# Last modulation section moved into the row-wise lane; weight-split low parts shared between VectorE and GpSimd

A Trainium2 kernel in Tile, reviewed for correctness before it was run.

## The reference

~~~python
import jax, jax.numpy as jnp
from jax import lax
import numpy as np
D_MODEL = 1024
BATCH = 1
SEQ = 256
DEPTH = 2
GRID_W = 64
CTX_LEN = 256
BRANCH_WIDTH = 512
N_BRANCH = 3
LRU_WIDTH = BRANCH_WIDTH
LRU_BLOCKS = 8
LRU_BLOCK = LRU_WIDTH // LRU_BLOCKS
LRU_C = 8.0
CONV_W = 4
CONV_LEFT = 2
HG_HEADS = 4
HG_DK = 128
HG_DV = BRANCH_WIDTH // HG_HEADS
HG_QK = HG_HEADS * HG_DK
HG_WIDTH = HG_HEADS * HG_DV
HG_CHUNK = 64
NA_HEADS = 8
NA_DH = BRANCH_WIDTH // NA_HEADS
NA_WIDTH = NA_HEADS * NA_DH
WIN_R = 8
WIN_C = 16
ROPE_BASE = 10000.0
MASK_VALUE = -1e30
D_FF = 4 * D_MODEL
EPS = 1e-6
PROJ_SIZES = (LRU_WIDTH, LRU_WIDTH, HG_QK, 2 * HG_QK, HG_WIDTH, HG_WIDTH, 3 * NA_WIDTH, N_BRANCH * D_MODEL)
D_IN = sum(PROJ_SIZES)
kernel_name = 'hybrid_rglru_hgrn2_natten_dit_block'
F32 = jnp.float32
def rms_norm(x, g):
    x32 = x.astype(F32)
    y = x32 * lax.rsqrt(jnp.mean(jnp.square(x32), axis=-1, keepdims=True) + EPS)
    return (y * g.astype(F32)).astype(x.dtype)
def modulation(cond, w, b):
    m = (jax.nn.silu(cond) @ w + b)[..., None, :]
    return jnp.split(m, 6, axis=-1)
def split_projection(p):
    idx = np.cumsum(PROJ_SIZES)[:-1].tolist()
    return jnp.split(p, idx, axis=-1)
def centred_depthwise_conv(x, w, b):
    T = x.shape[1]
    xp = jnp.pad(x, ((0, 0), (CONV_LEFT, CONV_W - 1 - CONV_LEFT), (0, 0)))
    out = b
    for j in range(CONV_W):
        out = out + xp[:, j:j + T] * w[j]
    return out
def _lin_combine(left, right):
    a_l, b_l = left
    a_r, b_r = right
    return a_l * a_r, a_r * b_l + b_r
def linear_scan(a, b, h0, reverse):
    a_cum, h = lax.associative_scan(_lin_combine, (a, b), reverse=reverse, axis=1)
    if h0 is not None:
        h = h + a_cum * h0[:, None]
    return h
def rglru_branch(x_in, gate_in, conv_w, conv_b, wa, ba, wx, bx, lam, h0):
    B, T, _ = x_in.shape
    xc = centred_depthwise_conv(x_in, conv_w, conv_b).astype(F32)
    xb = xc.reshape(B, T, LRU_BLOCKS, LRU_BLOCK)
    r = jax.nn.sigmoid(jnp.einsum('btni,dnio->dbtno', xb, wa.astype(F32)).reshape(2, B, T, LRU_WIDTH) + ba.astype(F32)[:, None, None])
    i = jax.nn.sigmoid(jnp.einsum('btni,dnio->dbtno', xb, wx.astype(F32)).reshape(2, B, T, LRU_WIDTH) + bx.astype(F32)[:, None, None])
    log_a = -LRU_C * r * jax.nn.softplus(-lam.astype(F32))[:, None, None]
    a = jnp.exp(log_a)
    b = jnp.sqrt(-jnp.expm1(2.0 * log_a)) * (i * xc[None])
    h0f, h0b = (None, None) if h0 is None else (h0[0], h0[1])
    hf = linear_scan(a[0], b[0], h0f, False)
    hb = linear_scan(a[1], b[1], h0b, True)
    y = ((hf + hb) * jax.nn.gelu(gate_in.astype(F32))).astype(x_in.dtype)
    return y, jnp.stack([hf[:, -1], hb[:, 0]])
def gated_linear_chunks(q, k, v, g, s0):
    B, T, H, _ = q.shape
    n = T // HG_CHUNK
    def chunks(t):
        return t.reshape(B, n, HG_CHUNK, H, t.shape[-1]).transpose(1, 0, 3, 2, 4)
    qc, kc, vc = chunks(q), chunks(k), chunks(v)
    bc = jnp.cumsum(chunks(g), axis=3)
    incl = jnp.tril(jnp.ones((HG_CHUNK, HG_CHUNK), dtype=bool))
    def step(S, inp):
        qi, ki, vi, bi = inp
        diff = bi[:, :, :, None, :] - bi[:, :, None, :, :]
        decay = jnp.where(incl[:, :, None], jnp.exp(jnp.minimum(diff, 0.0)), 0.0)
        att = jnp.einsum('bhtd,bhsd,bhtsd->bhts', qi, ki, decay)
        o = att @ vi + jnp.einsum('bhtd,bhde->bhte', qi * jnp.exp(bi), S)
        b_last = bi[:, :, -1:, :]
        S = jnp.exp(b_last[:, :, 0, :, None]) * S + jnp.einsum('bhsd,bhse->bhde', ki * jnp.exp(b_last - bi), vi)
        return S, o
    s_fin, o = lax.scan(step, s0, (qc, kc, vc, bc))
    return o.transpose(1, 0, 3, 2, 4).reshape(B, T, H, -1), s_fin
def hgrn2_direction(q, f_raw, v, lb, s0, reverse):
    f = lb + (1.0 - lb) * jax.nn.sigmoid(f_raw)
    g = jnp.log(f)
    k = 1.0 - f
    if reverse:
        q, k, v, g = (jnp.flip(t, axis=1) for t in (q, k, v, g))
    o, s = gated_linear_chunks(q, k, v, g, s0)
    if reverse:
        o = jnp.flip(o, axis=1)
    return o, s
def hgrn2_branch(q_raw, f_raw, i_raw, og_raw, lb, norm_g, s0):
    B, T, _ = q_raw.shape
    q = jax.nn.silu(q_raw.astype(F32)).reshape(B, T, HG_HEADS, HG_DK)
    f = f_raw.astype(F32).reshape(B, T, 2, HG_HEADS, HG_DK)
    v = i_raw.astype(F32).reshape(B, T, HG_HEADS, HG_DV)
    lbh = lb.reshape(2, HG_HEADS, HG_DK)
    if s0 is None:
        s0 = jnp.zeros((2, B, HG_HEADS, HG_DK, HG_DV), F32)
    o_f, s_f = hgrn2_direction(q, f[:, :, 0], v, lbh[0], s0[0], False)
    o_b, s_b = hgrn2_direction(q, f[:, :, 1], v, lbh[1], s0[1], True)
    o = rms_norm(o_f + o_b, norm_g) * jax.nn.sigmoid(og_raw.astype(F32).reshape(B, T, HG_HEADS, HG_DV))
    return o.reshape(B, T, HG_WIDTH).astype(q_raw.dtype), jnp.stack([s_f, s_b])
def na_heads(qkv, q_g, k_g):
    B, T, _ = qkv.shape
    qkv = qkv.reshape(B, T, 3, NA_HEADS, NA_DH)
    return rms_norm(qkv[:, :, 0], q_g), rms_norm(qkv[:, :, 1], k_g), qkv[:, :, 2]
def axial_rope(x):
    T, dh = x.shape[1], x.shape[-1]
    half = dh // 2
    nf = half // 2
    t = jnp.arange(T)
    inv_freq = ROPE_BASE ** (-jnp.arange(nf, dtype=F32) / nf)
    def rotate(xh, pos):
        ang = pos.astype(F32)[:, None] * inv_freq
        cos = jnp.cos(ang)[None, :, None, :]
        sin = jnp.sin(ang)[None, :, None, :]
        x1 = xh[..., :nf].astype(F32)
        x2 = xh[..., nf:].astype(F32)
        return jnp.concatenate([x1 * cos - x2 * sin, x2 * cos + x1 * sin], axis=-1)
    out = jnp.concatenate([rotate(x[..., :half], t // GRID_W), rotate(x[..., half:], t % GRID_W)], axis=-1)
    return out.astype(x.dtype)
def neighbourhood_attention(q, k, v, q_plain, k_ctx, v_ctx, rpb):
    B, T, H, dh = q.shape
    rows = T // GRID_W
    wr = min(WIN_R, rows)
    scale = dh ** -0.5
    r = jnp.arange(rows)
    key_rows = jnp.clip(r - wr // 2, 0, rows - wr)[:, None] + jnp.arange(wr)
    col = jnp.arange(GRID_W)
    c_start = jnp.clip(col - WIN_C // 2, 0, GRID_W - WIN_C)
    col_ok = (col[None, :] >= c_start[:, None]) & (col[None, :] < c_start[:, None] + WIN_C)
    d_row = key_rows - r[:, None] + (WIN_R - 1)
    d_col = jnp.clip(col[None, :] - col[:, None], -(WIN_C - 1), WIN_C - 1) + (WIN_C - 1)
    bias = rpb.astype(F32)[:, d_row[:, None, :, None], d_col[None, :, None, :]]
    qg = q.reshape(B, rows, GRID_W, H, dh)
    kg = k.reshape(B, rows, GRID_W, H, dh)[:, key_rows]
    vg = v.reshape(B, rows, GRID_W, H, dh)[:, key_rows]
    s_loc = jnp.einsum('brqhd,brwchd->bhrqwc', qg, kg).astype(F32) * scale + bias[None]
    s_loc = jnp.where(col_ok[:, None, :], s_loc, MASK_VALUE)
    s_ctx = jnp.einsum('brqhd,blhd->bhrql', q_plain.reshape(B, rows, GRID_W, H, dh), k_ctx).astype(F32) * scale
    n_loc = wr * GRID_W
    s = jnp.concatenate([s_loc.reshape(B, H, rows, GRID_W, n_loc), s_ctx], axis=-1)
    p = jax.nn.softmax(s, axis=-1).astype(v.dtype)
    p_loc = p[..., :n_loc].reshape(B, H, rows, GRID_W, wr, GRID_W)
    p_ctx = p[..., n_loc:]
    o = jnp.einsum('bhrqwc,brwchd->brqhd', p_loc, vg) + jnp.einsum('bhrql,blhd->brqhd', p_ctx, v_ctx)
    return o.reshape(B, T, H * dh)
def context_attention(q, k, v):
    B, L, H, dh = q.shape
    s = jnp.einsum('bqhd,bkhd->bhqk', q, k).astype(F32) * dh ** -0.5
    p = jax.nn.softmax(s, axis=-1).astype(v.dtype)
    return jnp.einsum('bhqk,bkhd->bqhd', p, v).reshape(B, L, H * dh)
def merge_branches(ya, yb, yc, gate_raw, w_branch, w_out):
    ys = jnp.stack([ya, yb, yc], axis=-2)
    proj = jnp.einsum('btnw,nwd->btnd', ys, w_branch)
    g = jax.nn.sigmoid(gate_raw.reshape(gate_raw.shape[:-1] + (N_BRANCH, D_MODEL)))
    return jnp.sum(g * proj, axis=-2) @ w_out
def sq_relu_ffn(u, w1, w2):
    return jnp.square(jax.nn.relu(u @ w1)) @ w2
def setup_inputs(seed: int = 0) -> dict:
    key = jax.random.key(seed)
    ks = jax.random.split(key, 26)
    def nrm(k, shape, s):
        return jax.random.normal(k, shape, F32) * s
    a0 = jax.random.uniform(ks[15], (DEPTH, 2, LRU_WIDTH), F32, 0.9, 0.999)
    root = a0 ** (1.0 / LRU_C)
    lru_lambda = jnp.log(root) - jnp.log1p(-root)
    return {
        'x': nrm(ks[0], (BATCH, SEQ, D_MODEL), 1.0),
        'c': nrm(ks[1], (BATCH, D_MODEL), 1.0),
        'ctx': nrm(ks[2], (BATCH, CTX_LEN, D_MODEL), 1.0),
        'c_ctx': nrm(ks[3], (D_MODEL,), 1.0),
        'ada_w': nrm(ks[4], (DEPTH, D_MODEL, 6 * D_MODEL), 0.5 * D_MODEL ** -0.5),
        'ada_b': nrm(ks[5], (DEPTH, 6 * D_MODEL), 0.02),
        'norm1_g': 1.0 + nrm(ks[6], (DEPTH, D_MODEL), 0.02),
        'norm2_g': 1.0 + nrm(ks[7], (DEPTH, D_MODEL), 0.02),
        'w_in': nrm(ks[8], (DEPTH, D_MODEL, D_IN), D_MODEL ** -0.5),
        'conv_w': nrm(ks[9], (DEPTH, CONV_W, LRU_WIDTH), CONV_W ** -0.5),
        'conv_b': nrm(ks[10], (DEPTH, LRU_WIDTH), 0.02),
        'lru_wa': nrm(ks[11], (DEPTH, 2, LRU_BLOCKS, LRU_BLOCK, LRU_BLOCK), LRU_BLOCK ** -0.5),
        'lru_ba': nrm(ks[12], (DEPTH, 2, LRU_WIDTH), 0.02),
        'lru_wx': nrm(ks[13], (DEPTH, 2, LRU_BLOCKS, LRU_BLOCK, LRU_BLOCK), LRU_BLOCK ** -0.5),
        'lru_bx': nrm(ks[14], (DEPTH, 2, LRU_WIDTH), 0.02),
        'lru_lambda': lru_lambda,
        'hg_lb_logits': nrm(ks[16], (2, DEPTH, HG_QK), 0.1),
        'hg_norm_g': 1.0 + nrm(ks[17], (DEPTH, HG_DV), 0.02),
        'na_q_norm_g': 1.0 + nrm(ks[18], (DEPTH, NA_DH), 0.02),
        'na_k_norm_g': 1.0 + nrm(ks[19], (DEPTH, NA_DH), 0.02),
        'na_rpb': nrm(ks[20], (DEPTH, NA_HEADS, 2 * WIN_R - 1, 2 * WIN_C - 1), 0.1),
        'w_branch': nrm(ks[21], (DEPTH, N_BRANCH, BRANCH_WIDTH, D_MODEL), BRANCH_WIDTH ** -0.5),
        'w_out': nrm(ks[22], (DEPTH, D_MODEL, D_MODEL), D_MODEL ** -0.5),
        'ffn_w1': nrm(ks[23], (DEPTH, D_MODEL, D_FF), D_MODEL ** -0.5),
        'ffn_w2': nrm(ks[24], (DEPTH, D_FF, D_MODEL), D_FF ** -0.5),
    }
def reference(x, c, ctx, c_ctx, ada_w, ada_b, norm1_g, norm2_g, w_in, conv_w, conv_b,
              lru_wa, lru_ba, lru_wx, lru_bx, lru_lambda, hg_lb_logits, hg_norm_g,
              na_q_norm_g, na_k_norm_g, na_rpb, w_branch, w_out, ffn_w1, ffn_w2):
    lb_soft = jax.nn.softmax(hg_lb_logits.astype(F32), axis=1)
    lower_bounds = jnp.cumsum(lb_soft, axis=1) - lb_soft[:, :1]
    h, hc = x, ctx
    for l in range(DEPTH):
        ctx_needed = l < DEPTH - 1
        sh1, sc1, gt1, sh2, sc2, gt2 = modulation(c, ada_w[l], ada_b[l])
        sh1c, sc1c, gt1c, sh2c, sc2c, gt2c = modulation(c_ctx, ada_w[l], ada_b[l])
        u = rms_norm(h, norm1_g[l]) * (1.0 + sc1) + sh1
        uc = rms_norm(hc, norm1_g[l]) * (1.0 + sc1c) + sh1c
        a_x, a_g, b_q, b_f, b_i, b_o, c_qkv, m_g = split_projection(u @ w_in[l])
        a_xc, a_gc, b_qc, b_fc, b_ic, b_oc, c_qkvc, m_gc = split_projection(uc @ w_in[l])
        lru_p = (conv_w[l], conv_b[l], lru_wa[l], lru_ba[l], lru_wx[l], lru_bx[l], lru_lambda[l])
        ya_c, lru_state = rglru_branch(a_xc, a_gc, *lru_p, None)
        ya, _ = rglru_branch(a_x, a_g, *lru_p, lru_state)
        lb = lower_bounds[:, l]
        yb_c, hg_state = hgrn2_branch(b_qc, b_fc, b_ic, b_oc, lb, hg_norm_g[l], None)
        yb, _ = hgrn2_branch(b_q, b_f, b_i, b_o, lb, hg_norm_g[l], hg_state)
        q_c, k_c, v_c = na_heads(c_qkvc, na_q_norm_g[l], na_k_norm_g[l])
        q_l, k_l, v_l = na_heads(c_qkv, na_q_norm_g[l], na_k_norm_g[l])
        yc = neighbourhood_attention(axial_rope(q_l), axial_rope(k_l), v_l, q_l, k_c, v_c, na_rpb[l])
        h = h + gt1 * merge_branches(ya, yb, yc, m_g, w_branch[l], w_out[l])
        h = h + gt2 * sq_relu_ffn(rms_norm(h, norm2_g[l]) * (1.0 + sc2) + sh2, ffn_w1[l], ffn_w2[l])
        if ctx_needed:
            yc_c = context_attention(q_c, k_c, v_c)
            hc = hc + gt1c * merge_branches(ya_c, yb_c, yc_c, m_gc, w_branch[l], w_out[l])
            hc = hc + gt2c * sq_relu_ffn(rms_norm(hc, norm2_g[l]) * (1.0 + sc2c) + sh2c, ffn_w1[l], ffn_w2[l])
    return h
_drawn_inputs = setup_inputs
def setup_inputs(seed=0):
    import zlib
    import numpy as np
    out = dict(_drawn_inputs(seed))
    spreads = {}
    factors = {'norm1_g': 4.786,
     'norm2_g': 4.712,
     'lru_ba': 30.378,
     'lru_bx': 22.491,
     'hg_lb_logits': 64.0,
     'hg_norm_g': 64.0,
     'na_q_norm_g': 24.288,
     'na_k_norm_g': 23.277,
     'na_rpb': 36.054,
     'conv_b': 2.839}
    for name, (base, spread) in spreads.items():
        noise = np.random.default_rng([zlib.crc32(name.encode()), seed]).standard_normal(out[name].shape)
        drawn = base * np.exp(spread * noise) if base else spread * noise
        out[name] = __import__('jax').numpy.asarray(drawn.astype(out[name].dtype))
    for name, factor in factors.items():
        out[name] = (out[name] * factor).astype(out[name].dtype)
    return out
~~~

## The kernel before

This version passed the check below.

Parts that the change does not touch are left out, as marked.

~~~python
from collections import deque
from contextlib import ExitStack
import numpy as np
import concourse.bass as bass
import concourse.tile as tile
from concourse import mybir
from concourse._compat import with_exitstack
F32 = mybir.dt.float32
F32R = mybir.dt.float32r
BF16 = mybir.dt.bfloat16
I32 = mybir.dt.int32
U8 = mybir.dt.uint8
AF = mybir.ActivationFunctionType
ALU = mybir.AluOpType
AX = mybir.AxisListType
P = 128
D = 1024
KD = D // P
TL = 256
T2 = 512
DEPTH = 2
EPS = 1e-6
NPIECE = 148
HB = 64
NLEV = 6
BRANCH_ORDER = (1, 0, 2)
MERGE = {
    0: "0gggggggppgpp 1ggpggpggpggp 2ggpggpggpggp",
    1: "0gggggggg 1gggggggg 2gg 0pppp 1pppp 2gggggg 2pppp",
}
ROW_SECTIONS = ((0, 2), (0, 3), (0, 4), (0, 5), (1, 0), (1, 1), (1, 2), (1, 3), (1, 4))
LAST_SECTION = (1, 5)
MIX_ORDER = ("tok", "ff", "fb", "hq", "ax", "ag", "og")
TOK_UNITS = ((0, 0), (1, 0), (0, 1), (1, 1), (0, 2), (1, 2), (0, 3), (1, 3), (2, 0), (2, 1), (3, 0), (2, 2), (3, 1), (2, 3), (3, 2), (3, 3))
CAPACITY, LIMIT, ROOT, MOST, DELAY = 1.35, 3.0, 1, 4, 3
N2, N4 = 25, 13
SPACING = {"H": 1, "A": 1, "L": 2, "N": 1, "X": 4}
PRM = {}
_o = 0
for _n, _w in (
    ("g1", 8), ("g2", 8), ("ada_b", 48), ("conv_w", 16), ("conv_b", 4), ("ba", 8), ("bx", 8),
    ("lam", 8), ("lbl", 16), ("hgg", 1), ("qg", 1), ("kg", 1),
):
    PRM[_n] = (_o, _w)
    _o += _w
NPRM = _o
NMOD = 64
# ... lines 48 to 57 left out
def piece_index():
    idx, n = {}, 0
    def add(key):
        nonlocal n
        idx[key] = n
        n += 1
    for j in range(4):
        for nm in MIX_ORDER:
            for key in mix_keys(nm, j):
                add(key)
    for _, br, what, i in merge_order(0):
        add((what, br, i))
# ... lines 70 to 79 left out
PIECE = piece_index()
class Piece:
    def __init__(self, keys, body, pre=None):
        self.keys, self.body, self.pre = keys, body, pre
class Lanes:
    def __init__(self):
        self.lanes, self.next, self.now, self.load = {}, {}, 0, 0.0
    def start(self, lane, steps):
        self.lanes.setdefault(lane, deque()).append(steps)
        self.next.setdefault(lane, 0)
    def step(self, lane):
        q = self.lanes.get(lane)
        while q:
            try:
                cost, more = next(q[0]) or (0.0, 0)
                self.load += cost
                self.next[lane] = self.now + max(SPACING[lane], self.load / CAPACITY + 1) + more
                return True
            except StopIteration:
                q.popleft()
        return False
    def tick(self):
        self.now += 1
        self.load = max(0.0, self.load - CAPACITY)
        n = 0
        for lane in sorted(self.lanes, key=lambda x: (x != "H", self.next[x])):
            if lane == "X" and self.lanes.get("N"):
                continue
            if self.next[lane] <= self.now and (self.load <= LIMIT or lane in "NX") and self.step(lane):
                n += 1
                if n == MOST:
                    break
    def flush(self, *lanes):
        for lane in lanes:
            while self.step(lane):
                pass
class State:
    pass
@with_exitstack
def hybrid_kernel(
    ctx: ExitStack, tc: tile.TileContext, xT, cT, wpack, ada0w, adaw, lastw, prm, lruw, biasd, consts, cs, gfr, masks, out
):
    nc = tc.nc
    pool = lambda name, bufs=1, **kw: ctx.enter_context(tc.tile_pool(name=name, bufs=bufs, **kw))
    cpool = pool("const")
    wpool = pool("w")
    big = pool("big")
    ps = pool("ps", space=bass.MemoryType.PSUM)
    PSUM_BUFS = {"acc": 2, "H": 2, "A": 2, "AV": 1, "L": 1}
    wk = pool("work")
    def scr(name):
        return two_k(name)
    def two_k(name, dt=F32):
        return wk.tile([P, T2], dt, tag="t2", name=name, bufs=N2)
    def four_k(name, shape=(2, T2), dt=F32):
        return wk.tile([P] + list(shape), dt, tag="t4", name=name, bufs=N4)
    def psum(tag, name):
        return ps.tile([P, T2], F32, tag=tag, name=name, bufs=PSUM_BUFS[tag])
    turn = [0]
    def acc4(name):
        turn[0] += 1
        return psum(("acc", "H")[turn[0] % 2], name)
    con = cpool.tile([P, P + 1], F32, name="con")
    sel = cpool.tile([P, 10], F32, name="sel")
    cst = cpool.tile([P, 2, 2, 64], F32, name="cst")
    gf = [cpool.tile([P, 4, 64], F32, name=f"gf{l}") for l in range(DEPTH)]
    ctab = cpool.tile([P, 2, 2, 2, 2, 64], F32, name="ctab")
    msk = cpool.tile([P, NLEV, HB], U8, name="msk")
    idh = cpool.tile([P, HB], F32, name="idh")
    cond = cpool.tile([P, KD, 2], F32, name="cond")
    cs32 = cpool.tile([P, KD, 32], F32, name="cs32")
    epst = cpool.tile([P, 2], F32, name="epst")
    prn = [cpool.tile([P, NMOD], F32, name=f"prn{l}") for l in range(DEPTH)]
    prb = cpool.tile([P, DEPTH, NPRM - NMOD], F32, name="prb")
    h = big.tile([P, KD, T2], F32, name="h")
    ident, ones = con[:, :P], con[:, P:]
    lbs, s8, hb, hg4, qg8 = [], [], [], [], []
    def par(l, nm):
        o, w = PRM[nm]
        return prn[l][:, o:o + w] if o < NMOD else prb[:, l, o - NMOD:o - NMOD + w]
    def arriving(l, key):
        raw = wpool.tile([P, 1024], F32, tag="raw", name="raw", bufs=3)
        nc.sync.dma_start(out=raw, in_=wpack[l * NPIECE + PIECE[key]])
        return raw
    def weights(l, key, raw=None, eng=nc.vector):
        cols = {"tok": 4 * P, "proj": 2 * P}.get(key[0], P)
        raw = arriving(l, key) if raw is None else raw
        lo = wpool.tile([P, 1024], F32R, tag="wlo", name="wlo", bufs=4)
        hi = wpool.tile([P, 1024], F32R, tag="whi", name="whi", bufs=4)
        split(hi, lo, raw, eng=eng)
        v = lambda t: t.rearrange("p (k c) -> p k c", c=cols)
        return v(hi), v(lo)
    def split(hi, lo, src, scale=None, eng=nc.vector):
        if scale is None:
            nc.scalar.copy(hi, src)
            eng.tensor_tensor(out=lo, in0=src, in1=hi.bitcast(F32), op=ALU.subtract)
        else:
            nc.scalar.mul(hi, src, scale)
            nc.vector.scalar_tensor_tensor(
                out=lo, in0=src, scalar=scale, in1=hi.bitcast(F32), op0=ALU.mult, op1=ALU.subtract
            )
    def mm3(dst, w, x, nk, c0, c1):
# ... lines 182 to 236 left out
    def layer_scalars():
        lg = par(0, "lbl").rearrange("p (d l h) -> p d l h", d=2, l=DEPTH)
        mx = cpool.tile([P, 2, 4], F32, name="lbmx")
        nc.vector.tensor_max(mx, lg[:, :, 0, :], lg[:, :, 1, :])
        e = cpool.tile([P, 2, DEPTH, 4], F32, name="lbe")
# ... lines 242 to 244 left out
        sm = cpool.tile([P, 2, 4], F32, name="lbsm")
# ... lines 246 to 249 left out
        cum = cpool.tile([P, 2, 4], F32, name="lbcum")
        for l in range(DEPTH):
            lb = cpool.tile([P, 2, 2, 4], F32, name=f"lb{l}")
# ... lines 253 to 261 left out
        small = lambda nm, w=8: cpool.tile([P, DEPTH, w], F32, name=nm)
# ... lines 263 to 285 left out
        for l in range(DEPTH):
            s8.append((sa[:, l], sb[:, l]))
            hb.append((ha[:, l], hx[:, l]))
            hg4.append(g4[:, l])
            qg8.append(g8[:, l])
    def rope_tables(l):
        for sc in range(2):
            for i, qk in enumerate((1, 0)):
                g = gf[l][:, 2 * sc + qk, :]
                for hd in range(2):
                    for tt in range(2):
                        nc.gpsimd.tensor_tensor(out=ctab[:, sc, tt, i, hd, :], in0=cst[:, sc, tt, :], in1=g, op=ALU.mult)
    mod = [cpool.tile([P, 3, 2, 16], F32, name=f"mod{l}") for l in range(DEPTH)]
    def modulation_rows():
        crow = [four_k("crow", (D,)) for _ in range(2)]
        for s in range(2):
            for half in range(2):
                p_ = spread(cs32[:, 4 * half:4 * half + 4, s], 4, "H")
                nc.scalar.copy(crow[s][:, half * T2:(half + 1) * T2], p_)
                yield
        raws = deque()
        def load(l, section, k):
            raw = four_k("arow", (D,))
            nc.sync.dma_start(out=raw, in_=adaw[ROW_SECTIONS.index((l, section)) * KD + k])
            raws.append(raw)
        todo = [(l, section, k) for l, section in ROW_SECTIONS for k in range(KD)]
        load(*todo[0])
        for i, (l, section, k) in enumerate(todo):
            if i + 1 < len(todo):
                load(*todo[i + 1])
            raw = raws.popleft()
            junk = wk.tile([P, D], BF16, tag="t2", name="junk", bufs=N2)
            for s in range(2):
                nc.vector.tensor_tensor_reduce(
                    out=junk, in0=raw, in1=crow[s], scale=1.0, scalar=0.0, op0=ALU.mult, op1=ALU.add,
                    accum_out=section_of(l, section, s)[:, k:k + 1],
                )
            if k == KD - 1:
                b = par(l, "ada_b")[:, section * 8:section * 8 + 8]
                md = mod[l][:, section // 2, :, (section % 2) * 8:(section % 2) * 8 + 8]
                nc.vector.tensor_tensor(
                    out=md, in0=md, in1=bass.AP(tensor=b.tensor, offset=b.offset, ap=[list(b.ap[0]), [0, 2], [1, 8]]), op=ALU.add
                )
                known.add((l, section))
            yield 2.4, 1 if l or section == 5 else 0
    def last_modulation():
        l, section = LAST_SECTION
        raws = []
        for k in range(KD):
            raws.append(four_k("araw", (4, TL)))
            nc.sync.dma_start(out=raws[k], in_=lastw[k].rearrange("p (a b) -> p a b", b=TL))
            yield
        pa = psum("AV", "ada")
        for k in range(KD):
            for g in range(4):
                nc.tensor.matmul(
                    pa[32 * g:32 * g + 32, :TL], lhsT=cs32[:, k, :], rhs=raws[k][:, g], start=(k == 0), stop=(k == KD - 1)
                )
            yield
        sb = scr("adasb")[:, :TL]
        nc.vector.tensor_copy(sb, pa[:, :TL])
        yield 0.4, 2
        pt = psum("L", "adat")
        for m in range(2):
            nc.tensor.matmul(pt[:, 8 * m:8 * m + 8], lhsT=sb[:, m * P:(m + 1) * P], rhs=sel[:, 2:], start=True, stop=True)
        src = pt[:, :16].rearrange("p (m g s) -> p m g s", g=4, s=2)
        b = par(l, "ada_b")[:, section * 8:section * 8 + 8].rearrange("p (g m) -> p m g", g=4)
        for s in range(2):
            dst = section_of(l, section, s).rearrange("p (g m) -> p m g", g=4)
            nc.vector.tensor_tensor(out=dst, in0=src[:, :, :, s], in1=b, op=ALU.add)
        known.add(LAST_SECTION)
    known = {(0, 0), (0, 1)}
    def section_of(l, section, s):
        return mod[l][:, section // 2, s, (section % 2) * 8:(section % 2) * 8 + 8]
    def mods(l, section, s):
        while (l, section) not in known:
            assert lanes.step("X")
        return section_of(l, section, s)
    sacc = [None, None, []]
    def new_sums():
        t = scr("sums")
        sacc[0], sacc[1] = t[:, :TL], t[:, TL:]
    def square(d, s, late=False):
        sl = slice(s * TL, (s + 1) * TL)
        if d == 0:
            nc.scalar.activation(sacc[s], h[:, d, sl], AF.Square)
        else:
            sq = scr("sqt")
            nc.scalar.activation(sq[:, :TL], h[:, d, sl], AF.Square)
            if d < KD - 1 or not late:
                nc.vector.tensor_add(sacc[s], sacc[s], sq[:, :TL])
            else:
                sacc[2].append(sq)
    def column_sums(parts, n, tag="A"):
        p_ = psum(tag, "nss")
        for c in range(n):
            for i, t in enumerate(parts):
# ... lines 383 to 386 left out
    def column_rstd(p_, n, name):
        t = cpool.tile([P, 4, 4], F32, name=name)
        return small_rstd(p_[:, :n], D, [t[:, i, :n] for i in range(4)])
    def spread(r, n, tag="A"):
        p_ = psum(tag, "rst")
        for c in range(n):
            col = r[:, c:c + 1]
# ... lines 394 to 397 left out
    def new_u():
        t = big.tile([P, 2, KD, T2], F32R, tag="x", name="x")
        return t[:, 0], t[:, 1], t
    def norm_scale(l, s, nm, sc_section):
        return cpool.tile([P, 8], F32, name=f"A_{nm}{l}{s}")
# ... lines 403 to 452 left out
    def hgrn(l, j, TF, Q, vtok, sog, ys):
# ... lines 454 to 468 left out
        def bc(c):
            return bass.AP(tensor=c.tensor, offset=c.offset, ap=[list(c.ap[0]), [0, nt], [1, HB]])
        def place(b, src, shift):
            ps_ = slice(b * HB, (b + 1) * HB)
            dst = custom(At[ps_], (b ^ shift) * HB, [[2 * TL, ns], [TL + P, 2], [1, HB]])
# ... lines 474 to 544 left out
        KT = scr("KT").rearrange("p (a b) -> p a b", b=P)
# ... lines 546 to 588 left out
    def attention(l, j, qk, vtok, bias, ys):
# ... lines 590 to 697 left out
        PT = {}
# ... lines 699 to 828 left out
    def mixer_pieces(l):
        T = T2 if l == 0 else TL
# ... lines 831 to 949 left out
    def merge_pieces(l):
        T = T2 if l == 0 else TL
# ... lines 952 to 970 left out
        def proj_piece(bi, br, dp):
            def pre():
                if dp == 0:
                    lanes.flush(lane_of[br])
                    m.y = []
                    for k in range(4):
                        if T == TL:
                            if k % 2 == 0:
                                yw = four_k("yhi", (2, 2, T), F32R)
                            m.y.append(yw[:, k % 2])
                            split(yw[:, k % 2, 0], yw[:, k % 2, 1], st.ys[4 * br + k][:, :T])
                            continue
                        if k % 2 == 0:
                            yh, yl = four_k("yhi", (2, T), F32R), four_k("ylo", (2, T), F32R)
                        m.y.append((yh[:, k % 2], yl[:, k % 2]))
                        split(*m.y[k], st.ys[4 * br + k][:, :T])
                if l == 0 and bi == 0 and dp == 2:
                    lanes.start("X", modulation_rows())
            def proj(ws):
                whi, wlo = ws[0]
                for d in (2 * dp, 2 * dp + 1):
# ... lines 992 to 1002 left out
                    if bi == 2:
                        m.hi[d] = two_k("mhi", F32R)
                        if T == TL:
                            m.wide[d] = m.hi[d].rearrange("p (a b) -> p a b", a=2)
                            m.hi[d], m.lo[d] = m.hi[d][:, :TL], m.hi[d][:, TL:]
                        elif d % 2 == 0:
                            two = four_k("mlo", (2, T), F32R)
                            m.lo[d], m.lo[d + 1] = two[:, 0], two[:, 1]
                        split(m.hi[d], m.lo[d], m.sum[d], 0.5)
            out_pieces.append(Piece([(l, ("proj", br, dp))], proj, pre))
        for bi, br, what, i in merge_order(l):
            (gate_piece if what == "gate" else proj_piece)(bi, br, i)
        def pre_out():
            st.u2 = new_u()
            new_sums()
            if l > 0:
                st.late = last_modulation()
        def finished(d, s):
            square(d, s, l > 0)
            if l > 0:
                next(st.late)
        def after(s):
            lanes.start("N", normed(st.u2, l, s, "g2", 4, 3, (2, DELAY)[s] if l == 0 else 0))
        merged = (lambda k: (m.hi[k], m.lo[k])) if T > TL else m.wide.__getitem__
        out_pieces += down_pieces(l, "out", (), merged, 2, T, finished, after, pre_out)
        return out_pieces
    def residual(l, p_, d, section, s):
        sl = slice(s * TL, (s + 1) * TL)
        for part in (sl,) if l == 0 else (slice(0, TL), slice(TL, T2)):
            nc.vector.scalar_tensor_tensor(
                out=h[:, d, sl], in0=p_[:, part], scalar=mods(l, section, s)[:, d:d + 1], in1=h[:, d, sl],
                op0=ALU.mult, op1=ALU.add,
            )
    def down_pieces(l, kind, sub, x, section, T, finished, after, pre=None):
        ns = T // TL
        out_pieces = []
        split_last = after is not None and ns > 1
        first_pair = kind == "out" and ns == 1
        if first_pair:
            def pair(ws):
                pp = [acc4("pd") for _ in ws]
                yield from mm3_wide_pairs(pp, ws, x, 8)
                for d, p_ in enumerate(pp):
                    residual(l, p_, d, section, 0)
                    finished(d, 0)
            out_pieces.append(Piece([(l, (kind,) + sub + (d,)) for d in range(2)], pair, pre))
        for d in range(2 if first_pair else 0, 4 if split_last else 8):
            def body(ws, d=d):
                p_ = acc4("pd")
                yield from products(p_, ws[0], x, 8, T)
                for s in range(ns):
                    residual(l, p_, d, section, s)
                    finished(d, s)
                if after is not None and d == 7:
                    after(0)
            out_pieces.append(Piece([(l, (kind,) + sub + (d,))], body, pre if d == 0 else None))
        if split_last:
            def group(ws):
                pp = [acc4("pd") for _ in ws]
                for s in range(ns):
                    for i, (p_, w) in enumerate(zip(pp, ws)):
                        yield from mm3(p_, w, x, 8, s * TL, (s + 1) * TL)
                        residual(l, p_, 4 + i, section, s)
                        finished(4 + i, s)
                    after(s)
            out_pieces.append(Piece([(l, (kind,) + sub + (d,)) for d in range(4, 8)], group))
        return out_pieces
    def ffn_pieces(l):
        T = T2 if l == 0 else TL
        last = l == DEPTH - 1
        out_pieces = []
        m = State()
        m.hid = {}
        def open_ffn():
            lanes.step("N")
            for _ in range(5):
                next(st.late)
            lanes.step("N")
            for _ in range(3):
                next(st.late)
            lanes.start("X", st.late)
        def fin(q, i, p_):
            if T == TL:
                rl = summed(p_, T)
                nc.vector.scalar_tensor_tensor(out=rl, in0=rl, scalar=0.0, in1=rl, op0=ALU.max, op1=ALU.mult)
                m.hid[q, i] = two_k("hhi", F32R).rearrange("p (a b) -> p a b", a=2)
                split(m.hid[q, i][:, 0], m.hid[q, i][:, 1], rl)
                return
            if i % 2 == 0:
                m.two = four_k("hlo", (2, T), F32R)
            m.hid[q, i] = two_k("hhi", F32R)[:, :T], m.two[:, i % 2]
            rl = scr("rl")[:, :T]
            nc.scalar.activation(rl, p_[:, :T], AF.Relu)
            nc.vector.tensor_mul(rl, rl, rl)
            split(*m.hid[q, i], rl)
        def up(q):
            i0 = 0
            if q == 0 and T > TL:
                i0 = 4
                def group(ws):
                    pp = [acc4("pf") for _ in ws]
                    yield from mm3_pairs(pp, ws, by_k(st.u2), KD, 0, TL)
                    lanes.flush("N")
                    for i in (0, 2):
                        yield from mm3_pairs(pp[i:i + 2], ws[i:i + 2], by_k(st.u2), KD, TL, T2)
                        fin(0, i, pp[i])
                        fin(0, i + 1, pp[i + 1])
                out_pieces.append(Piece([(l, ("f1", 0, i)) for i in range(4)], group, first_half))
            if q == 0 and T == TL:
                i0 = 2
                def pair(ws):
                    pp = [acc4("pf") for _ in ws]
                    yield from mm3_wide_pairs(pp, ws, by_k_wide(st.u2), KD)
                    for i, p_ in enumerate(pp):
                        fin(0, i, p_)
                out_pieces.append(Piece([(l, ("f1", 0, i)) for i in range(2)], pair, open_ffn))
            for i in range(i0, 8):
                def body(ws, i=i):
                    p_ = acc4("pf")
                    yield from products(p_, ws[0], by_k(st.u2) if T > TL else by_k_wide(st.u2), KD, T)
                    fin(q, i, p_)
                out_pieces.append(Piece([(l, ("f1", q, i))], body))
        def done(d, s):
            if last:
                nc.sync.dma_start(out=out[:, d, :], in_=h[:, d, :TL])
            else:
                square(d, s)
        def after(s):
            if not last:
                lanes.start("N", normed(st.u, l + 1, s, "g1", 1, 0, (2, DELAY)[s]))
        def pre_last():
            if not last:
                st.u = new_u()
                new_sums()
        def down(q):
            if q < 3:
                return down_pieces(l, "f2", (q,), lambda k: m.hid[q, k], 5, T, lambda d, s: None, None)
            return down_pieces(l, "f2", (q,), lambda k: m.hid[q, k], 5, T, done, after, pre_last)
        up(0)
        for q in range(1, 4):
            up(q)
            out_pieces += down(q - 1)
        out_pieces += down(3)
        return out_pieces
    def start():
        nc.sync.dma_start(out=cond, in_=cT)
        nc.scalar.dma_start(out=prb, in_=prm[:, :, NMOD:].rearrange("l p n -> p l n"))
        nc.scalar.dma_start(out=prn[0], in_=prm[0][:, :NMOD])
        nc.scalar.dma_start(out=con, in_=consts[:, :P + 1])
        nc.scalar.dma_start(out=sel, in_=consts[:, P + 1:P + 11])
        for k in range(0, KD, 2):
            nc.sync.dma_start(out=h[:, k:k + 2, :], in_=xT[:, k:k + 2, :])
        raws, sbs = {}, {}
        def load(k):
            if k < KD:
                raws[k] = [four_k("a0", (4, 2 * P)) for _ in range(2)]
                for i in range(2):
                    nc.sync.dma_start(out=raws[k][i], in_=ada0w[k][:, 4 * i:4 * i + 4])
        first = {}
        def load_part(i):
            if i not in first and i < 4:
                first[i] = arriving(0, ("tok", 0, i))
        st.first = {}
        def split_part(i, eng=nc.vector):
            if i not in st.first and i < 4:
                st.first[i] = weights(0, ("tok", 0, i), first[i], eng)
        for k in range(5):
            if k % 2 == 0:
# ... lines 1171 to 1173 left out
        nc.scalar.activation(epst[:, 1:2], epst[:, 0:1], AF.Tanh)
        nc.vector.memset(cs32, 0.0)
        idle = two_k("idle0", BF16)
        nc.vector.memset(idle, 0.0)
        sig = cpool.tile([P, KD, 2], F32, name="sigc")
        nc.scalar.activation(sig, cond, AF.Tanh, scale=0.5)
        nc.vector.tensor_scalar(out=sig, in0=sig, scalar1=0.5, scalar2=0.5, op0=ALU.mult, op1=ALU.add)
        nc.vector.tensor_tensor(out=cs32[:, :, 0:2], in0=cond, in1=sig, op=ALU.mult)
        sums = scr("sums")
        nc.scalar.activation(sums, h[:, 0, :], AF.Square)
        for k in range(1, KD):
            sq = scr("sqt")
            nc.scalar.activation(sq, h[:, k, :], AF.Square)
            if k < KD - 1:
                nc.vector.tensor_add(sums, sums, sq)
        st.u = new_u()
        a = cpool.tile([P, 2, 8], F32, name="A_start")
        pt = psum("L", "adat")
        def busy(n):
            p_ = psum("acc", "idle")
            for _ in range(n):
                nc.tensor.matmul(p_, lhsT=idle[:, :P], rhs=idle, start=True, stop=True)
        def products(k):
            pa = psum("A", "ada00")
            for i in range(KD):
                r0 = 32 * (i % 4)
                nc.tensor.matmul(
                    pa[r0:r0 + 32, :2 * P], lhsT=cs32[:, i, :], rhs=raws[k][i // 4][:, i % 4, :], start=(i < 4), stop=(i >= 4)
                )
            sbs[k] = scr("sb0")[:, :2 * P]
            nc.vector.tensor_copy(sbs[k], pa[:, :2 * P])
        def turned(k):
            dst = pt[:, 4 * k:4 * k + 4]
            for i in range(2):
                nc.tensor.matmul(dst[:, 2 * i:2 * i + 2], lhsT=sbs[k][:, i * P:(i + 1) * P], rhs=sel[:, 0:2], start=True, stop=True)
            ab = par(0, "ada_b")
            ab = bass.AP(tensor=ab.tensor, offset=ab.offset + k, ap=[list(ab.ap[0]), [8, 2], [0, 2]])
            md = mod[0][:]
            md = bass.AP(tensor=md.tensor, offset=md.offset + k, ap=[list(md.ap[0]), [8, 2], [16, 2]])
            nc.vector.tensor_tensor(out=md, in0=dst.rearrange("p (c s) -> p c s", c=2), in1=ab, op=ALU.add)
            for s in range(2):
                nc.vector.scalar_tensor_tensor(
                    out=a[:, s, k:k + 1], in0=mods(0, 1, s)[:, k:k + 1], scalar=1.0, in1=par(0, "g1")[:, k:k + 1],
                    op0=ALU.add, op1=ALU.mult,
                )
                modulated(st.u, st.r[s], a[:, s], mods(0, 0, s), k, s)
        def arrive():
            busy(36)
            r = column_rstd(column_sums([sums, sq], 4, "H"), 4, "r_start")
            split_part(0, nc.gpsimd)
            busy(4)
            products(0)
            p_ = spread(r, 4, "AV")
            st.r = [p_[:, :TL], p_[:, TL:]]
            turned(0)
            products(1)
            turned(1)
        def later():
            nc.sync.dma_start(out=prn[1], in_=prm[1][:, :NMOD])
            nc.sync.dma_start(out=cst, in_=cs)
            for l in range(DEPTH):
                nc.sync.dma_start(out=gf[l], in_=gfr[l])
                for i in (0, 2):
                    nc.gpsimd.tensor_scalar_mul(gf[l][:, i], gf[l][:, i], 0.125)
            nc.sync.dma_start(out=idh, in_=consts[:, P + 11:])
            mskf = two_k("mskf").rearrange("p (a b) -> p a b", b=HB)[:, :NLEV]
            nc.sync.dma_start(out=mskf, in_=masks)
            nc.gpsimd.tensor_copy(msk, mskf)
        def ahead(k, n):
            if n == (0 if k else 5):
                if k + 2 < KD:
                    products(k + 2)
                if k % 2 == 0:
                    load_part(k // 2 + 3)
                    split_part(k // 2 + 1)
                load(k + 5)
                if k == 2:
                    later()
                if k == 4:
                    fetch(2)
            if n == 5 and k + 2 < KD:
                turned(k + 2)
        st.ahead = ahead
        with tc.manual_schedule(engines={mybir.EngineType.PE}):
            arrive()
    pieces = []
    for l in range(DEPTH):
        for head in mixer_pieces(l):
            pieces += head
        pieces += merge_pieces(l) + ffn_pieces(l)
    todo = [key for p in pieces for key in p.keys]
    ready = deque()
    pos = [0]
    def fetch(n):
        while len(ready) < n and pos[0] < len(todo):
            l, key = todo[pos[0]]
            ready.append(weights(l, key))
            pos[0] += 1
    start()
    for piece in pieces:
        if piece.pre is not None:
            piece.pre()
        fetch(len(piece.keys))
        ws = [ready.popleft() for _ in piece.keys]
        if ws:
            fetch(max(1, 4 - len(ws)))
        for _ in piece.body(ws):
            lanes.tick()
    lanes.flush(*list(lanes.lanes))
def _lay(inputs):
    f = {k: np.ascontiguousarray(np.asarray(v)) for k, v in inputs.items()}
    x, ctx = f["x"][0], f["ctx"][0]
    toks = np.concatenate([x, ctx], axis=0)
    a = {}
    a["xT"] = toks.T.reshape(KD, P, T2).transpose(1, 0, 2)
    a["cT"] = np.stack([f["c"][0], f["c_ctx"]], -1).reshape(KD, P, 2).transpose(1, 0, 2)
    wp = np.empty((DEPTH, NPIECE, P, 1024), np.float32)
    fold = lambda w, nk: w.reshape(nk, P, -1).transpose(1, 0, 2).reshape(P, 1024)
    col0 = {"ax": 0, "ag": 512, "hq": 1024, "ff": 1536, "fb": 2048, "og": 3072}
    for l in range(DEPTH):
        w = f["w_in"][l]
        for key, i in PIECE.items():
            nm = key[0]
            if nm in col0:
                c = col0[nm] + key[1] * P
                wp[l, i] = fold(w[:, c:c + P], 8)
            elif nm == "tok":
                r, j = slice(key[2] * 256, (key[2] + 1) * 256), key[1]
                cols = [w[r, c + j * P:c + (j + 1) * P] for c in (2560, 4608, 4096, 3584)]
                wp[l, i] = fold(np.concatenate(cols, 1), 2)
            elif nm == "gate":
                c = 5120 + key[1] * D + key[2] * P
                wp[l, i] = fold(w[:, c:c + P], 8)
            elif nm == "proj":
                wp[l, i] = fold(f["w_branch"][l, key[1]][:, key[2] * 256:(key[2] + 1) * 256], 4)
            elif nm == "out":
                wp[l, i] = fold(f["w_out"][l][:, key[1] * P:(key[1] + 1) * P], 8)
            elif nm == "f1":
                c = key[1] * D + key[2] * P
                wp[l, i] = fold(f["ffn_w1"][l][:, c:c + P], 8)
            else:
                wp[l, i] = fold(f["ffn_w2"][l][key[1] * D:(key[1] + 1) * D, key[2] * P:(key[2] + 1) * P], 8)
    a["wpack"] = wp.reshape(DEPTH * NPIECE, P, 1024)
    a["ada0w"] = f["ada_w"][0][:, :2048].reshape(KD, P, 2, KD, P).transpose(3, 1, 0, 2, 4).reshape(KD, P, KD, 2 * P)
    section = lambda l, i: f["ada_w"][l][:, i * D:(i + 1) * D]
    a["adaw"] = np.concatenate([section(*i).T.reshape(KD, P, D) for i in ROW_SECTIONS])
    a["lastw"] = section(*LAST_SECTION).reshape(KD, P, D)
    pm = np.empty((DEPTH, P, NPRM), np.float32)
    tl = lambda v: v.reshape(-1, P).T
    for l in range(DEPTH):
        for nm, v in (
            ("g1", tl(f["norm1_g"][l])), ("g2", tl(f["norm2_g"][l])), ("ada_b", tl(f["ada_b"][l])),
            ("conv_w", f["conv_w"][l].reshape(4, 4, P).transpose(2, 1, 0).reshape(P, 16)),
            ("conv_b", tl(f["conv_b"][l])),
            ("ba", f["lru_ba"][l].reshape(2, 4, P).transpose(2, 1, 0).reshape(P, 8)),
            ("bx", f["lru_bx"][l].reshape(2, 4, P).transpose(2, 1, 0).reshape(P, 8)),
            ("lam", f["lru_lambda"][l].reshape(2, 4, P).transpose(2, 1, 0).reshape(P, 8)),
            ("lbl", f["hg_lb_logits"].reshape(2, DEPTH, 4, P).transpose(3, 0, 1, 2).reshape(P, 16)),
            ("hgg", f["hg_norm_g"][l].reshape(P, 1)),
            ("qg", np.tile(f["na_q_norm_g"][l], 2).reshape(P, 1)),
            ("kg", np.tile(f["na_k_norm_g"][l], 2).reshape(P, 1)),
        ):
            o, w = PRM[nm]
            pm[l, :, o:o + w] = v
    a["prm"] = pm
    lw = np.zeros((DEPTH, 4, P, 2, 2, P), np.float32)
    for gi, nm in enumerate(("lru_wa", "lru_wx")):
        w = f[nm].reshape(DEPTH, 2, 4, 2, 64, 64)
        for b in range(2):
            lw[:, :, b * 64:(b + 1) * 64, :, gi, b * 64:(b + 1) * 64] = w[:, :, :, b].transpose(0, 2, 3, 1, 4)
    a["lruw"] = lw.reshape(DEPTH, 4, P, 4, P)
    r = np.arange(4)
    col = np.arange(64)
    d_row = r[None, :] - r[:, None] + 7
    d_col = np.clip(col[None, :] - col[:, None], -15, 15) + 15
    start = np.clip(col - 8, 0, 48)
    ok = (col[None, :] >= start[:, None]) & (col[None, :] < start[:, None] + 16)
    b = f["na_rpb"][:, :, d_row[:, None, :, None], d_col[None, :, None, :]]
    b = np.where(ok[None, None, None, :, None, :], b, np.float32(-1e30)).reshape(DEPTH, 4, 2, 2, P, TL)
    a["biasd"] = b.transpose(0, 1, 4, 2, 3, 5).reshape(DEPTH, 4, P, 4, TL)
    i = np.arange(P)
    con = np.zeros((P, P + 11 + HB), np.float32)
    con[:, :P] = np.eye(P)
    con[:, P] = 1.0
    con[:, P + 1] = i % 32 == 0
    con[:, P + 2] = i % 32 == 1
    inv = np.float32(10000.0) ** (-np.arange(16, dtype=np.float32) / np.float32(16))
    t = np.arange(TL)
    dd = np.arange(64)
    pos = np.where(dd[None, :] < 32, t[:, None] // 64, t[:, None] % 64).astype(np.float32)
    ang = pos * inv[dd % 16][None, :]
    sgn = np.where(dd % 32 < 16, np.float32(-1.0), np.float32(1.0))
    tab = np.stack([np.cos(ang), np.sin(ang) * sgn]).astype(np.float32)
    a["cs"] = tab.reshape(2, 2, P, 64).transpose(2, 0, 1, 3)
    swap = dd ^ 16
    gr = np.stack([f["na_q_norm_g"], f["na_k_norm_g"], f["na_q_norm_g"][:, swap], f["na_k_norm_g"][:, swap]], 1)
    a["gfr"] = np.broadcast_to(gr[:, None], (DEPTH, P, 4, 64))
    for g in range(4):
        for s in range(2):
            con[:, P + 3 + 2 * g + s] = i == 32 * g + s
    con[:, P + 11:] = i[:, None] % HB == i[None, :HB]
    a["consts"] = con
    mk = np.zeros((P, NLEV, HB), np.float32)
    rows, cols = i[:, None] % HB, i[None, :HB]
    for lev in range(NLEV):
        mk[:, lev] = (rows >> (lev + 1) == cols >> (lev + 1)) & (rows >> lev != cols >> lev)
    a["masks"] = mk
    return {k: np.ascontiguousarray(v) for k, v in a.items()}
_ORDER = ["xT", "cT", "wpack", "ada0w", "adaw", "lastw", "prm", "lruw", "biasd", "consts", "cs", "gfr", "masks"]
def build(nc, arrays):
    args = [
        nc.dram_tensor(f"in_{n}", arrays[n].shape, mybir.dt.from_np(arrays[n].dtype), kind="ExternalInput").ap()
        for n in _ORDER
    ]
    args.append(nc.dram_tensor("out_0", (P, KD, TL), F32, kind="ExternalOutput").ap())
    with tile.TileContext(nc) as tc:
        hybrid_kernel(tc, *args)
def kernel(**inputs):
    import concourse.bacc as bacc
    from concourse.bass_utils import run_bass_kernel_spmd
    arrays = _lay(inputs)
    nc = bacc.Bacc("TRN2", target_bir_lowering=False, num_devices=1)
    build(nc, arrays)
    r = run_bass_kernel_spmd(nc, [{f"in_{n}": arrays[n] for n in _ORDER}], core_ids=[0])
    o = r.results[0]["out_0"]
    return np.ascontiguousarray(o.transpose(2, 1, 0).reshape(1, TL, D))
~~~

## The change

The gate modulation for layer 1's FFN was computed by a dedicated TensorE path with its own weight array, selector columns and interleaving calls. It now joins the other sections in `modulation_rows`, so `last_modulation`, `lastw` and eight selector columns disappear and `open_ffn` simply finishes the norm. To relieve VectorE, the fp32r low parts of every second streamed weight piece, and of the first four FFN pieces of each layer, are computed on GpSimd.

~~~diff
--- before.py
+++ after.py
@@ -27,10 +27,9 @@
 MERGE = {
     0: "0gggggggppgpp 1ggpggpggpggp 2ggpggpggpggp",
     1: "0gggggggg 1gggggggg 2gg 0pppp 1pppp 2gggggg 2pppp",
 }
-ROW_SECTIONS = ((0, 2), (0, 3), (0, 4), (0, 5), (1, 0), (1, 1), (1, 2), (1, 3), (1, 4))
-LAST_SECTION = (1, 5)
+ROW_SECTIONS = ((0, 2), (0, 3), (0, 4), (0, 5), (1, 0), (1, 1), (1, 2), (1, 3), (1, 4), (1, 5))
 MIX_ORDER = ("tok", "ff", "fb", "hq", "ax", "ag", "og")
 TOK_UNITS = ((0, 0), (1, 0), (0, 1), (1, 1), (0, 2), (1, 2), (0, 3), (1, 3), (2, 0), (2, 1), (3, 0), (2, 2), (3, 1), (2, 3), (3, 2), (3, 3))
 CAPACITY, LIMIT, ROOT, MOST, DELAY = 1.35, 3.0, 1, 4, 3
 N2, N4 = 25, 13
@@ -116,9 +115,9 @@
 class State:
     pass
 @with_exitstack
 def hybrid_kernel(
-    ctx: ExitStack, tc: tile.TileContext, xT, cT, wpack, ada0w, adaw, lastw, prm, lruw, biasd, consts, cs, gfr, masks, out
+    ctx: ExitStack, tc: tile.TileContext, xT, cT, wpack, ada0w, adaw, prm, lruw, biasd, consts, cs, gfr, masks, out
 ):
     nc = tc.nc
     pool = lambda name, bufs=1, **kw: ctx.enter_context(tc.tile_pool(name=name, bufs=bufs, **kw))
     cpool = pool("const")
@@ -139,9 +138,9 @@
     def acc4(name):
         turn[0] += 1
         return psum(("acc", "H")[turn[0] % 2], name)
     con = cpool.tile([P, P + 1], F32, name="con")
-    sel = cpool.tile([P, 10], F32, name="sel")
+    sel = cpool.tile([P, 2], F32, name="sel")
     cst = cpool.tile([P, 2, 2, 64], F32, name="cst")
     gf = [cpool.tile([P, 4, 64], F32, name=f"gf{l}") for l in range(DEPTH)]
     ctab = cpool.tile([P, 2, 2, 2, 2, 64], F32, name="ctab")
     msk = cpool.tile([P, NLEV, HB], U8, name="msk")
@@ -327,34 +326,8 @@
                     out=md, in0=md, in1=bass.AP(tensor=b.tensor, offset=b.offset, ap=[list(b.ap[0]), [0, 2], [1, 8]]), op=ALU.add
                 )
                 known.add((l, section))
             yield 2.4, 1 if l or section == 5 else 0
-    def last_modulation():
-        l, section = LAST_SECTION
-        raws = []
-        for k in range(KD):
-            raws.append(four_k("araw", (4, TL)))
-            nc.sync.dma_start(out=raws[k], in_=lastw[k].rearrange("p (a b) -> p a b", b=TL))
-            yield
-        pa = psum("AV", "ada")
-        for k in range(KD):
-            for g in range(4):
-                nc.tensor.matmul(
-                    pa[32 * g:32 * g + 32, :TL], lhsT=cs32[:, k, :], rhs=raws[k][:, g], start=(k == 0), stop=(k == KD - 1)
-                )
-            yield
-        sb = scr("adasb")[:, :TL]
-        nc.vector.tensor_copy(sb, pa[:, :TL])
-        yield 0.4, 2
-        pt = psum("L", "adat")
-        for m in range(2):
-            nc.tensor.matmul(pt[:, 8 * m:8 * m + 8], lhsT=sb[:, m * P:(m + 1) * P], rhs=sel[:, 2:], start=True, stop=True)
-        src = pt[:, :16].rearrange("p (m g s) -> p m g s", g=4, s=2)
-        b = par(l, "ada_b")[:, section * 8:section * 8 + 8].rearrange("p (g m) -> p m g", g=4)
-        for s in range(2):
-            dst = section_of(l, section, s).rearrange("p (g m) -> p m g", g=4)
-            nc.vector.tensor_tensor(out=dst, in0=src[:, :, :, s], in1=b, op=ALU.add)
-        known.add(LAST_SECTION)
     known = {(0, 0), (0, 1)}
     def section_of(l, section, s):
         return mod[l][:, section // 2, s, (section % 2) * 8:(section % 2) * 8 + 8]
     def mods(l, section, s):
@@ -1014,14 +987,10 @@
             (gate_piece if what == "gate" else proj_piece)(bi, br, i)
         def pre_out():
             st.u2 = new_u()
             new_sums()
-            if l > 0:
-                st.late = last_modulation()
         def finished(d, s):
             square(d, s, l > 0)
-            if l > 0:
-                next(st.late)
         def after(s):
             lanes.start("N", normed(st.u2, l, s, "g2", 4, 3, (2, DELAY)[s] if l == 0 else 0))
         merged = (lambda k: (m.hi[k], m.lo[k])) if T > TL else m.wide.__getitem__
         out_pieces += down_pieces(l, "out", (), merged, 2, T, finished, after, pre_out)
@@ -1073,15 +1042,9 @@
         out_pieces = []
         m = State()
         m.hid = {}
         def open_ffn():
-            lanes.step("N")
-            for _ in range(5):
-                next(st.late)
-            lanes.step("N")
-            for _ in range(3):
-                next(st.late)
-            lanes.start("X", st.late)
+            lanes.flush("N")
         def fin(q, i, p_):
             if T == TL:
                 rl = summed(p_, T)
                 nc.vector.scalar_tensor_tensor(out=rl, in0=rl, scalar=0.0, in1=rl, op0=ALU.max, op1=ALU.mult)
@@ -1148,9 +1111,9 @@
         nc.sync.dma_start(out=cond, in_=cT)
         nc.scalar.dma_start(out=prb, in_=prm[:, :, NMOD:].rearrange("l p n -> p l n"))
         nc.scalar.dma_start(out=prn[0], in_=prm[0][:, :NMOD])
         nc.scalar.dma_start(out=con, in_=consts[:, :P + 1])
-        nc.scalar.dma_start(out=sel, in_=consts[:, P + 1:P + 11])
+        nc.scalar.dma_start(out=sel, in_=consts[:, P + 1:P + 3])
         for k in range(0, KD, 2):
             nc.sync.dma_start(out=h[:, k:k + 2, :], in_=xT[:, k:k + 2, :])
         raws, sbs = {}, {}
         def load(k):
@@ -1234,9 +1197,9 @@
             for l in range(DEPTH):
                 nc.sync.dma_start(out=gf[l], in_=gfr[l])
                 for i in (0, 2):
                     nc.gpsimd.tensor_scalar_mul(gf[l][:, i], gf[l][:, i], 0.125)
-            nc.sync.dma_start(out=idh, in_=consts[:, P + 11:])
+            nc.sync.dma_start(out=idh, in_=consts[:, P + 3:])
             mskf = two_k("mskf").rearrange("p (a b) -> p a b", b=HB)[:, :NLEV]
             nc.sync.dma_start(out=mskf, in_=masks)
             nc.gpsimd.tensor_copy(msk, mskf)
         def ahead(k, n):
@@ -1263,12 +1226,14 @@
         pieces += merge_pieces(l) + ffn_pieces(l)
     todo = [key for p in pieces for key in p.keys]
     ready = deque()
     pos = [0]
+    def low_part_engine(key, i):
+        return nc.gpsimd if i % 2 or (key[0] == "f1" and key[1] == 0 and key[2] < 4) else nc.vector
     def fetch(n):
         while len(ready) < n and pos[0] < len(todo):
             l, key = todo[pos[0]]
-            ready.append(weights(l, key))
+            ready.append(weights(l, key, eng=low_part_engine(key, pos[0])))
             pos[0] += 1
     start()
     for piece in pieces:
         if piece.pre is not None:
@@ -1316,9 +1281,8 @@
     a["wpack"] = wp.reshape(DEPTH * NPIECE, P, 1024)
     a["ada0w"] = f["ada_w"][0][:, :2048].reshape(KD, P, 2, KD, P).transpose(3, 1, 0, 2, 4).reshape(KD, P, KD, 2 * P)
     section = lambda l, i: f["ada_w"][l][:, i * D:(i + 1) * D]
     a["adaw"] = np.concatenate([section(*i).T.reshape(KD, P, D) for i in ROW_SECTIONS])
-    a["lastw"] = section(*LAST_SECTION).reshape(KD, P, D)
     pm = np.empty((DEPTH, P, NPRM), np.float32)
     tl = lambda v: v.reshape(-1, P).T
     for l in range(DEPTH):
         for nm, v in (
@@ -1351,9 +1315,9 @@
     b = f["na_rpb"][:, :, d_row[:, None, :, None], d_col[None, :, None, :]]
     b = np.where(ok[None, None, None, :, None, :], b, np.float32(-1e30)).reshape(DEPTH, 4, 2, 2, P, TL)
     a["biasd"] = b.transpose(0, 1, 4, 2, 3, 5).reshape(DEPTH, 4, P, 4, TL)
     i = np.arange(P)
-    con = np.zeros((P, P + 11 + HB), np.float32)
+    con = np.zeros((P, P + 3 + HB), np.float32)
     con[:, :P] = np.eye(P)
     con[:, P] = 1.0
     con[:, P + 1] = i % 32 == 0
     con[:, P + 2] = i % 32 == 1
@@ -1367,20 +1331,17 @@
     a["cs"] = tab.reshape(2, 2, P, 64).transpose(2, 0, 1, 3)
     swap = dd ^ 16
     gr = np.stack([f["na_q_norm_g"], f["na_k_norm_g"], f["na_q_norm_g"][:, swap], f["na_k_norm_g"][:, swap]], 1)
     a["gfr"] = np.broadcast_to(gr[:, None], (DEPTH, P, 4, 64))
-    for g in range(4):
-        for s in range(2):
-            con[:, P + 3 + 2 * g + s] = i == 32 * g + s
-    con[:, P + 11:] = i[:, None] % HB == i[None, :HB]
+    con[:, P + 3:] = i[:, None] % HB == i[None, :HB]
     a["consts"] = con
     mk = np.zeros((P, NLEV, HB), np.float32)
     rows, cols = i[:, None] % HB, i[None, :HB]
     for lev in range(NLEV):
         mk[:, lev] = (rows >> (lev + 1) == cols >> (lev + 1)) & (rows >> lev != cols >> lev)
     a["masks"] = mk
     return {k: np.ascontiguousarray(v) for k, v in a.items()}
-_ORDER = ["xT", "cT", "wpack", "ada0w", "adaw", "lastw", "prm", "lruw", "biasd", "consts", "cs", "gfr", "masks"]
+_ORDER = ["xT", "cT", "wpack", "ada0w", "adaw", "prm", "lruw", "biasd", "consts", "cs", "gfr", "masks"]
 def build(nc, arrays):
     args = [
         nc.dram_tensor(f"in_{n}", arrays[n].shape, mybir.dt.from_np(arrays[n].dtype), kind="ExternalInput").ap()
         for n in _ORDER
~~~

## The check

The check is the build for the chip, then a run in the instruction-level simulator with its race detector on. The run must end, and the outputs must be finite and agree with the reference within bounds. The ways it can end:

A. it passes
B. a data race: two accesses to the same memory (SBUF, PSUM or DRAM) that nothing orders, a PSUM bank conflict among them
C. a semaphore race: a wait that different increments can meet, or an increment or clear that is not ordered with a wait and can change what the wait sees
D. deadlock or hang: instructions wait on each other for ever, whether the build finds the cycle, the simulator stops, or the run times out
E. NaN or inf turns up in an output or on the way
F. wrong values: finite, but they differ from the reference by more than the check allows
G. a read of memory that was never written or still holds another tile's data, or an access out of bounds
H. the build refuses the kernel: no space, an operand or instruction that the hardware rules do not allow, or a check of the builder such as low-precision accumulation
I. the chip stops the program with an error

## The review, before the run

**Section (1,5) in the row lane.** `ROW_SECTIONS` has 10 entries, so `adaw` holds 80 row blocks. `ROW_SECTIONS.index((l, section)) * KD + k` reaches at most 9*8+7 = 79. Each block is `section.T.reshape(KD, P, D)`, so the reduction puts channel k*128+p into column k, as `residual` reads it. The destination is `mod[1][:, 2, s, 8:16]`, inside `[P, 3, 2, 16]`. The bias is columns 40 to 47 of `ada_b`, held in `prn[1]`. `known.add` comes before the last yield of the section. A consumer that arrives early is served by `assert lanes.step("X")`, and the generator still has steps until (1,5) is known. No use comes before its write.

**Removed state.** `st.late` goes from all three visible users: `pre_out`, `finished` and `open_ffn`. `square(d, s, l > 0)` still defers the last square to `sacc[2]`. `lanes.flush("N")` traces every norm write before the FFN pair reads `st.u2`. `normed` may force X steps through `mods`, but X is a different generator, so nothing re-enters itself.

**Constants.** `sel` is `consts[:, P+1:P+3]`, two columns, matching `sel[:, 0:2]` in `turned`. `idh` is `consts[:, P+3:]`, HB columns of a P+3+HB array. The parameter list and `_ORDER` both lose `lastw` at the same place.

**GpSimd low parts.** The form is `eng.tensor_tensor(out=lo, in0=src, in1=hi.bitcast(F32), op=ALU.subtract)`. All operands are in SBUF, so GpSimd's lack of PSUM access does not matter. The passing version already ran this instruction on GpSimd through `split_part(0, nc.gpsimd)`, with the same shape and F32R output. ScalarE writes `hi`, GpSimd reads `hi` and `raw`, and TensorE reads `lo`. All are pool tiles, so Tile orders them, reuse of the 3 raw and 4 wlo/whi slots included. The order of tile creation in `weights` is unchanged. Each core touches only its own partitions, so the cross-core Pool hazard does not arise. Port sharing with VectorE costs time only.

**`low_part_engine`.** It is defined before `start()`, and `ahead` calls `fetch` only later. `pos[0]` is read before its increment. The f1 test indexes `key[2]` only on f1 keys, which have three entries.

**Slots, the place of least trust.** `modulation_rows` now makes 84 steps instead of 76. It keeps two `crow` and up to two `arow` tiles of t4 (13 slots), plus one short-lived `junk` of t2 (25 slots), for about 40 more ticks.
- In layer 0's FFN, two generations of four `hlo` tiles plus these four make 12, which fits.
- In layer 1's FFN, `hid` uses t2 only: 16 tiles plus `rl` and `junk`, which fits.
- If the lane spills into layer 1's mixer, it takes four t4 slots beside the HGRN and attention tiles, whose counts are not shown. A mixer peak of ten or more t4 tiles during those ticks could be a slot deadlock at build.
- The spill would fall early in the mixer, when few lanes are open. Layer 0's merge already runs X beside four `yhi`/`ylo` tiles and the remaining attention lane.
- The eight `araw` tiles that layer 1's output stage used are gone.

**PSUM.** The change only removes tiles from tags AV and L and adds none.

**Numerics.** Section (1,5) becomes an fp32 multiply-accumulate over 1024 terms, as for the nine other row sections. `junk` is bf16 but never read. The GpSimd subtraction is the same fp32 operation on the same operands.

Chances: A 0.78, B 0.02, C 0.01, D 0.10, E 0.01, F 0.03, G 0.02, H 0.03, I 0.00.

Forecast: A

## The result

The version passed the check. It also gave the right result on a Trainium2 chip.

## Why

**The moved section.** Storage, source and consumer still agree. `ROW_SECTIONS` now has ten entries, and both the host array and the kernel index derive from that tuple. The last block is 9*8+7 = 79 of 80. `section(*i).T.reshape(KD, P, D)` puts one output channel per partition, so `accum_out=section_of(l, section, s)[:, k:k + 1]` fills columns 8 to 15 of the last slot of `mod[1]`. Had the host kept a nine-entry list, the kernel would have indexed past the array.

**Use after production.** `mods` loops on `while (l, section) not in known` and pulls lane X, so the sixteen reductions (eight steps, two streams each) and the bias add are traced before `residual` reads the section. From there Tile orders the accesses on `mod[1]`. `known.add((l, section))` stands before the yield. After it, a forced pull of the final section would have found the generator exhausted: `lanes.step` returns False in that case, and the `assert` would stop the build. Section (1,5) is now the last in its lane, as (1,4) was the last of the row generator before, so this order matters for it.

**The FFN opening.** The old `open_ffn` alternated two N steps with pulls from `st.late`. `lanes.flush("N")` drains the lane, so all norm writes are traced before the pair reads `by_k_wide(st.u2)`. Draining too little could have let the pair read parts of `st.u2` that the norm had not yet written. Any `next(st.late)` left behind would have failed on a missing attribute.

**Constants.** The array is P+3+HB wide, `sel` takes columns P+1 and P+2, and `idh` takes `consts[:, P + 3:]`, exactly HB columns. An `idh` load left at `P + 11` would have offered 56 columns for 64.

**The low parts on GpSimd.** The instruction has SBUF operands only: `eng.tensor_tensor(out=lo, in0=src, in1=hi.bitcast(F32), op=ALU.subtract)`. The earlier version, which passed, already issued it through `split_part(0, nc.gpsimd)`, so the F32R output from that engine was proven. Allocation order inside `weights` is the same for either engine, and Tile orders ScalarE's `hi`, GpSimd's `lo` and the matmuls. Moving an instruction that reads PSUM, such as the `scalar_tensor_tensor` in `residual`, would have been different, because GpSimd has no PSUM access.

**Slots.** `modulation_rows` makes 84 steps instead of 76. It holds two `crow`, up to two `arow`, and a short-lived `junk`. In layer 0's FFN, two generations of four `hlo` tiles plus these four make 12 of 13. One more long-lived t4 tile would use the last slot. The change also takes away eight `araw` tiles from layer 1's output stage.

**Numerics.** The section becomes a 1024-term fp32 sum in the form the nine others use. `junk` is BF16, but nothing reads it.

**What stays open.** The pass shows that no slot deadlock arose. It does not show on which tick the longer lane ended, nor how near layer 1's mixer came to 13 t4 tiles, since the HGRN and attention bodies are left out. No run with only one of the two changes is shown, and no timing, so the gain from sharing the splits is not shown. The slips named here are not run.

## On a chip

For this version the question is answered for the values of the run made, since the result states that it was also right on a Trainium2 chip. A check of values does not show what sharing the SBUF port pair between VectorE and GpSimd costs: the Trainium skill, page "SBUF — State Buffer", describes an exclusive lock, so where two instructions contend for the pair the second is blocked and the cost is time. No timing of this version is shown.

## The review in hindsight

The forecast was right. The step that decided it was "The passing version already ran this instruction on GpSimd through `split_part(0, nc.gpsimd)`, with the same shape and F32R output", together with tracing section (1,5) from `ROW_SECTIONS` through `mods` to `residual`. The column arithmetic for `sel` and `idh` closed the other large source of doubt.

The slot count was worked with numbers for the FFN of both layers. For layer 1's mixer the review said openly that the counts were not shown, and kept 0.10 for a deadlock. That was a fair reserve: nothing visible could have closed it.

One small weakness is "about 40 more ticks". It follows from spacing 4 plus the extra 1 over eight steps, but that is only an estimate: the load term can stretch a step and the lane waits while N is occupied, whereas a forced pull in `mods` takes no tick at all. The conclusion did not depend on the number.

## What to carry to other kernels

When a special path is folded into a general one, check that host layout, index and consumer all agree with one list, and that the last item of a generator is marked done before its final yield. When instructions move to GpSimd, check that every operand is in SBUF and look for the same instruction already running there. A longer background lane holds its tiles longer, so recount the slots of each shared tag in every phase it can now reach. Columns removed from a packed constant array must be followed through every slice offset.
